# A change to a kernel

A Trainium2 kernel in raw Bass for eight cores. Each change is traced through the code before it is run; then its result is given, and at the end why.

## The inputs

From the reference program:

~~~python
D_MODEL = 1024
BATCH = 4
SEQ = 4096
DEPTH = 1
HEAD_DIM = 64
HEADS_PER_GROUP = D_MODEL // 128
ATT_GROUPS = ((128, 1), (512, 4), (2048, 16))
N_ATT_GROUPS = len(ATT_GROUPS)
N_ATT_HEADS = N_ATT_GROUPS * HEADS_PER_GROUP
ATT_WIDTH = N_ATT_HEADS * HEAD_DIM
ATT_OUT_WIDTH = HEADS_PER_GROUP * HEAD_DIM
ROT_DIM = HEAD_DIM // 4
ROPE_THETA = 500000.0
Q_BLOCK = 128
POOL_WINDOWS = (2, 4, 8, 16)
POOL_GROUPS = len(POOL_WINDOWS)
POOL_GROUP_WIDTH = D_MODEL // 8
POOL_WIDTH = POOL_GROUPS * POOL_GROUP_WIDTH
IN_WIDTH = 3 * ATT_WIDTH + POOL_WIDTH + 2 * D_MODEL
D_FF = -(-8 * D_MODEL // (3 * 256)) * 256
NORM_EPS = 1e-6
kernel_name = "hybrid_dilated_attn_pool_gated_block"
def setup_inputs(seed: int = 0) -> dict:
    key = jax.random.key(seed)
    ks = jax.random.split(key, 16)
    f32 = jnp.float32
    def dense(k, shape, fan_in):
        return jax.random.normal(k, shape, f32) * (fan_in ** -0.5)
    def gain(k, shape):
        return jnp.ones(shape, f32) + 0.02 * jax.random.normal(k, shape, f32)
    return {
        "x": jax.random.normal(ks[0], (BATCH, SEQ, D_MODEL), f32),
        "norm_mix": gain(ks[1], (DEPTH, D_MODEL)),
        "w_in": dense(ks[2], (DEPTH, D_MODEL, IN_WIDTH), D_MODEL),
        "w_pool_group": dense(ks[3], (DEPTH, POOL_GROUPS, POOL_GROUP_WIDTH, POOL_GROUP_WIDTH), POOL_GROUP_WIDTH),
        "pool_scale": gain(ks[4], (DEPTH, POOL_WIDTH)),
        "w_att_branch": dense(ks[5], (DEPTH, ATT_OUT_WIDTH, D_MODEL), ATT_OUT_WIDTH),
        "w_pool_branch": dense(ks[6], (DEPTH, POOL_WIDTH, D_MODEL), POOL_WIDTH),
        "w_out": dense(ks[7], (DEPTH, D_MODEL, D_MODEL), D_MODEL),
        "norm_ffn": gain(ks[8], (DEPTH, D_MODEL)),
        "w_ffn_gate": dense(ks[9], (DEPTH, D_MODEL, D_FF), D_MODEL),
        "w_ffn_up": dense(ks[10], (DEPTH, D_MODEL, D_FF), D_MODEL),
        "w_ffn_down": dense(ks[11], (DEPTH, D_FF, D_MODEL), D_FF),
        "norm_final": gain(ks[12], (D_MODEL,)),
    }
~~~

## The kernel

This version passes the check below. Parts that the changes do not touch are left out, as marked.

~~~python
import numpy as np
import concourse.bass as bass
import concourse.mybir as mybir
from concourse.bass_utils import run_bass_kernel_spmd
from contextlib import ExitStack
F32 = mybir.dt.float32
BF16 = mybir.dt.bfloat16
ALU = mybir.AluOpType
AF = mybir.ActivationFunctionType
D = 1024
S = 4096
NT = 2048
DFF = 2816
NJ = 22
EPS = 1e-6
# ... lines 16 to 25 stand in the diff
ACC = A0 + 14112
WP = A0 + 18208
PT = A0 + 21280
RP, RPS, RT1, RT2 = A0 + 22816, A0 + 23584, A0 + 24352, A0 + 24736
# ... lines 30 to 38 stand in the diff
class Tok:
    __slots__ = ("sem", "val")
    def __init__(self, sem, val):
        self.sem, self.val = sem, val
class DSem:
    def __init__(self, sem):
        self.sem, self.cnt = sem, 0
class Prog:
    ENGS = ("pe", "act", "dve", "pool", "sp")
    CE = ("pe", "act", "dve", "pool")
    def __init__(self, nc, es):
        self.nc, self.es = nc, es
        self.ops = {e: [] for e in self.ENGS}
        self.esem = {e: es.enter_context(nc.semaphore("es_" + e)) for e in self.CE}
        self.ecnt = {e: 0 for e in self.CE}
# ... lines 54 to 56 left out
    def dsem(self):
        self.nsem += 1
        return DSem(self.es.enter_context(self.nc.semaphore(f"ds{self.nsem}")))
    def _waits(self, eng, after):
        waits = []
        for t in after:
# ... lines 63 to 68 left out
            waits.append((t.sem, t.val))
        return waits
    def op(self, eng, fn, after=()):
        waits = self._waits(eng, after)
        self.ecnt[eng] += 1
        self.ops[eng].append((waits, fn, (self.esem[eng], 1)))
        return Tok(self.esem[eng], self.ecnt[eng])
    def dma(self, q, out, in_, ds, after=()):
        waits = self._waits(q, after)
        ds.cnt += 16
        self.ops[q].append((waits, lambda e: e.dma_start(out=out, in_=in_), (ds.sem, 16)))
        t = Tok(ds.sem, ds.cnt)
        self.dma_out.append(t)
        return t
    def wait(self, eng, after):
        waits = self._waits(eng, after)
        if waits:
            self.ops[eng].append((waits, None, None))
    def barrier(self):
        best = {}
        for t in self.dma_out:
            if id(t.sem) not in best or best[id(t.sem)].val < t.val:
                best[id(t.sem)] = t
        toks = [Tok(self.esem[e], self.ecnt[e]) for e in self.CE if self.ecnt[e] > 0] + list(best.values())
        self.dma_out = []
        for e in self.ENGS:
            self.wait(e, toks)
    def emit(self):
        with self.nc.Block() as block:
            for e, deco in (("pe", block.tensor), ("act", block.scalar), ("dve", block.vector),
                            ("pool", block.gpsimd), ("sp", block.sync)):
                ops = self.ops[e]
                def body(eng, ops=ops):
                    for waits, fn, inc in ops:
                        for s, v in waits:
                            eng.wait_ge(s, v)
                        if fn is not None:
                            ins = fn(eng)
                            if inc is not None:
                                ins.then_inc(inc[0], inc[1])
                deco(body)
# ... lines 110 to 126 left out
def build_program():
    nc = bass.Bass("TRN2", target_bir_lowering=False)
    dr = lambda n, s, k="ExternalInput": nc.dram_tensor(n, list(s), F32, kind=k).ap()
    T = dict(
        x=dr("x", [128, 8 * 4096]), w_in=dr("w_in", [128, 8 * 7168]), tab=dr("tab", [128, 7488]), cst=dr("cst", [128, 128]),
        msk=dr("msk", [128, 1024]), wpg=dr("wpg", [128, 512]), wab=dr("wab", [128, 4 * D]), wpb=dr("wpb", [128, 4 * D]),
        wout=dr("wout", [128, 8 * D]), wgu=dr("wgu", [128, 16 * DFF]), wd=dr("wd", [128, 8 * DFF]),
        oT=dr("oT", [D, NT], "ExternalOutput"),
        rin=nc.dram_tensor("rin", [2, 32 * 6144], BF16, kind="Internal").ap(),
        rout=nc.dram_tensor("rout", [2, 32 * 6144], BF16, kind="Internal").ap())
    with ExitStack() as es:
        P = Prog(nc, es)
# ... lines 139 to 141 left out
def _body(nc, es, P, T):
    x, w_in, tab, cst, msk, wpg, wab, wpb, wout, wgu, wd, oT, rin, rout = [
        T[k] for k in ("x", "w_in", "tab", "cst", "msk", "wpg", "wab", "wpb", "wout", "wgu", "wd", "oT", "rin", "rout")]
    nview = [0]
    def at(name, off, n, dt):
        return nc.alloc_sbuf_tensor_at(name, [128, n], dt, offset=BASE + 4 * off)[:, :]
    ps_s = es.enter_context(nc.psum_tensor("ps_s", [128, 1024], F32))
    ps_o = es.enter_context(nc.psum_tensor("ps_o", [128, 1024], F32))
    ps_p = es.enter_context(nc.psum_tensor("ps_p", [128, 2048], F32))
    PSB = [ps_s[:, 0:512], ps_s[:, 512:1024], ps_o[:, 0:512], ps_o[:, 512:1024]] + \
          [ps_p[:, 512 * i:512 * i + 512] for i in range(4)]
    def f32(name, off, n):
        nview[0] += 1
        return at(f"{name}{nview[0]}", off, n, F32)
    def bf(name, off, n):
        nview[0] += 1
        return at(f"{name}{nview[0]}", off, n, BF16)
    def mm(out, lhsT, rhs, start, stop, after=()):
        return P.op("pe", lambda e: e.matmul(out, lhsT=lhsT, rhs=rhs, start=start, stop=stop), after)
    def mmx(out, lhsT, rhs, start, stop, after=()):
        return P.op("pe", lambda e: e.matmul(out, lhsT=lhsT, rhs=rhs, start=start, stop=stop,
                                             skip_group_check=True), after)
    def act(out, in_, func, after=(), **kw):
        return P.op("act", lambda e: e.activation(out=out, in_=in_, func=func, **kw), after)
    def tt(out, in0, in1, op, after=()):
        return P.op("dve", lambda e: e.tensor_tensor(out=out, in0=in0, in1=in1, op=op), after)
    def stt(out, in0, scalar, in1, op0, op1, after=()):
        return P.op("dve", lambda e: e.scalar_tensor_tensor(out=out, in0=in0, scalar=scalar, in1=in1,
                                                            op0=op0, op1=op1), after)
    uth = at("uth", UT_H, 16384, BF16).rearrange("p (c t) -> p c t", c=8)
    uto = at("uto", UT_O, 16384, BF16).rearrange("p (c t) -> p c t", c=8)
    att = at("att", ATT, 8192, BF16).rearrange("p (c t) -> p c t", c=4)
    cstv = at("cst_s", CST, 128, F32)
    mskv = at("msk_s", MSK, 1024, BF16)
    onev = at("one_s", ONE, 128, BF16)
    tabv = at("tab_s", TABO, 7488, BF16)
    wpv = [at(f"wp{i}", o, 3072, BF16).rearrange("p (c n) -> p c n", c=8) for i, o in enumerate((WP, WP + 1536, WP2))]
    t_cst = P.dma("sp", cstv, cst, P.dsem())
    t_one = P.op("dve", lambda e: e.memset(onev, 1.0))
    def tile_of(w, o, c, n):
        return w[:, o:o + c * n].rearrange("p (c n) -> p c n", c=c)
    d_wp = [P.dsem() for _ in range(3)]
    d_tab = [P.dsem() for _ in range(3)]
    t_wp = [P.dma("pool", wpv[u], tile_of(w_in, 3072 * u, 8, 384), d_wp[u]) for u in range(2)]
    t_msk = P.dma("pool", mskv, msk, P.dsem())
    def load_tab(g, after):
        c = slice(TOFF[g], TOFF[g] + LQK[g] // 2)
        return P.dma("pool", tabv[:, c], tab[:, c], d_tab[g], after=after)
    bank_free = [None] * 4
    nbank = [0]
    def take_bank():
        k = nbank[0] % 4
        nbank[0] += 1
        return k, PSB[4 + k]
    xbuf = [at("xs0", ATT, 4096, F32), at("xs1", ACC, 4096, F32), at("xs2", QK_OFF[2], 4096, F32)]
    rsv = [at(f"rs{j}", NTMP + 512 * j, 512, F32) for j in range(2)]
    d_x = [P.dsem() for _ in PIECES]
    t_u = [None] * len(PIECES)
# ... lines 200 to 206 stand in the diff
    def squares(i):
        ts = []
        for c in range(8):
            o, p = u_of(i)[:, c, :], piece[i][:, c, :]
            ts.append(tt(o, p, p, ALU.mult, after=[t_ld[i]]) if i == 0 and c % 2 else
                      act(o, p, AF.Square, after=[t_ld[i]]))
        return ts
    def normalize(i, ts):
        n = PIECES[i][1]
        k, ps = take_bank()
        t = None
        for c in range(8):
            t = mm(ps[:, 0:n], onev, u_of(i)[:, c, :], c == 0, c == 7, after=[ts[c], t_one, bank_free[k]])
        r = rsv[i % 2][:, 0:n]
        t_ln = act(r, ps[:, 0:n], AF.Ln, after=[t, t_cst, t_u[i - 2] if i > 1 else None], scale=1.0 / D,
                   bias=cstv[:, 96:97])
        bank_free[k] = t_ln
        t = act(r, r, AF.Exp, after=[t_ln], scale=-0.5)
        for c in range(8):
            t_uc[i][c] = t_u[i] = stt(u_of(i)[:, c, :], piece[i][:, c, :], cstv[:, c:c + 1], r, ALU.mult, ALU.mult,
                                      after=[t])
    qk = [at(f"qk{g}", QK_OFF[g], LQK[g], BF16) for g in range(3)]
    vs = [at(f"v{g}", V_OFF[g], NBLK[g] * 192, BF16).rearrange("p (b k) -> p b k", k=192) for g in range(3)]
    acc = [at(f"acc{e}", ACC + 2048 * e, 2048, F32) for e in range(2)]
# ... lines 231 to 236 stand in the diff
        t_ones[g] = P.op("dve", lambda e: e.memset(vs[g][:, :, 64:128], 1.0), after)
    slot_free = [None] * 3
    t_v = [None] * 12
    t_rope = [None] * 12
    def qk_item(u, wcol, src, col, n, dst, d, i_src=None):
        def emit():
            k, ps = take_bank()
            t = None
            for c in range(8):
                t = mm(ps[:, 0:n], wpv[u % 3][:, c, wcol:wcol + 128], src[:, c, col:col + n], c == 0, c == 7,
                       after=[t_wp[u], bank_free[k], t_uc[i_src][c] if i_src is not None else None])
            bank_free[k] = act(dst, by_residue(ps[:, 0:n], d), AF.Copy, after=[t, slot_free[u % 3]])
        return emit
    def v_item(u, batch, i_src=None):
        g = u % 3
        d = GROUPS[g][1]
        def emit():
            k, ps = take_bank()
            t = None
            for i, (b, src, s0) in enumerate(batch):
                for c in range(8):
                    t = mm(ps[:, i * 128:(i + 1) * 128], src[:, c, s0:s0 + 127 * d + 1:d], wpv[u % 3][:, c, 256:384],
                           c == 0, c == 7, after=[t_wp[u], bank_free[k], t_uc[i_src][c] if i_src is not None else None])
            nb, b0 = len(batch), batch[0][0]
            by = batch[1][0] - b0 if nb > 1 else 1
            outv = vs[g][:, b0:b0 + by * (nb - 1) + 1:by, :].rearrange("p b (h k) -> p b h k", k=64)[:, :, 0:3:2, :]
            inv = ps[:, 0:nb * 128].rearrange("p (b h k) -> p b h k", b=nb, h=2)
            if u < 2:
                t_v[u] = bank_free[k] = P.op("dve", lambda e: e.tensor_copy(out=outv, in_=inv), [t, slot_free[g]])
            else:
                t_v[u] = bank_free[k] = act(outv, inv, AF.Copy, after=[t, slot_free[g]])
        return emit
    d_r = [P.dsem() for _ in range(4)]
    rope_free = [None]
    def rope_gather(u):
# ... lines 272 to 276 left out
        t_q = Tok(P.esem["act"], P.ecnt["act"])
        for e in range(2):
            t = P.dma("sp", rows[16 * e:16 * e + 16, :], qk[g][64 * e:64 * e + 16, :], d_r[0], after=[t_q])
        t2 = P.dma("sp", rp[:, 0:n // 4], fine, d_r[1], after=[t, rope_free[0]])
        for e in range(2):
            for h in range(2):
# ... lines 283 to 304 stand in the diff
        rope_free[0] = ts
    def v_blocks(g):
        d = GROUPS[g][1]
        blocks = []
        for b in range(16):
            r, qb = divmod(b, 16 // d)
            blocks.append((b, uto, r + 128 * d * qb))
        for r in range(d):
            blocks.append((16 + r, uth, 2048 - 128 * d + r))
        return blocks
    def own_item(u, typ, m, i_src=None):
        g = u % 3
        d = GROUPS[g][1]
        return qk_item(u, 128 * typ, uto, 512 * m, 512, own_dst(qk[g][:, 2048 * typ:2048 * typ + 2048], d, m), d, i_src)
# ... lines 319 to 333 left out
    s_free = [None]
    pt_free = [None] * 3
    o_free = [None, None]
    acc_t = [None, None]
    att_done = [None] * 4
    norm_q = []
    nstep = [0]
    pend = []
# ... lines 342 to 352 left out
    def scores(u, s):
# ... lines 354 to 357 left out
        for q, (b, pb) in enumerate(step_blocks(g, s)):
# ... lines 359 to 365 left out
        s_free[0] = t
        mk = mask_of(g, s)
        for e in range(2):
            pe_ = pts[i][:, 512 * e:512 * e + 512]
            t_m = tt(pe_, pe_, mk, ALU.mult, after=[t, t_msk])
        pend.append((u, s, i, t_m))
    def weighted(item):
        u, s, i, t_m = item
        g = u % 3
        sp = u // 3
        m = s // 2
        tl = None
        for q, (b, pb) in enumerate(step_blocks(g, s)):
            for e in range(2):
                c = 256 * (s % 2) + 128 * q
                o = ps_o[:, 512 * e + c:512 * e + c + 128]
                p0 = 512 * e + 256 * q
                mmx(o, vs[g][:, pb, 64 * e:64 * e + 128], pts[i][:, p0:p0 + 128], s % 2 == 0 and q == 0, False,
                    after=[t_m, t_v[u], t_ones[g], o_free[e]])
                tl = mmx(o, vs[g][:, b, 64 * e:64 * e + 128], pts[i][:, p0 + 128:p0 + 256], False,
                         s % 2 == 1 and q == 1)
        pt_free[i] = tl
        if s == 7:
            slot_free[g] = tl
        if s % 2 == 0:
            return
        for e in range(2):
            po = ps_o[:, 512 * e:512 * e + 512]
            av = chunk_view(acc[e], g, m)
            if g == 0:
                acc_t[e] = o_free[e] = act(av, po, AF.Copy, after=[tl, att_done[m]])
            else:
                acc_t[e] = o_free[e] = tt(av, chunk_cont(po, g), av, ALU.add, after=[tl, acc_t[e]])
        if u % 3 == 2 and m == 3:
            for c in range(4):
                norm_q.append((sp, c))
    def finish(sp, c):
        j = c % 2
        nt = ntm[j]
        cols = slice(512 * c, 512 * c + 512)
        den = [acc[0][64:128, cols], acc[1][0:64, cols]]
        t = None
        for e in range(2):
            t = act(nt[64 * e:64 * e + 64, :], den[e], AF.Ln, after=[acc_t[0], acc_t[1], nt_free[j]])
        t = act(nt, nt, AF.Exp, after=[t], scale=-1.0)
        for e in range(2):
            pr = slice(64 * e, 64 * e + 64)
            att_done[c] = tt(att[pr, sp, cols], acc[e][pr, cols], nt[pr, :], ALU.mult, after=[t])
        nt_free[j] = att_done[c]
    steps = [(u, s) for u in range(12) for s in range(8)]
# ... lines 416 to 422 stand in the diff
        if len(pend) > 2:
            weighted(pend.pop(0))
        if norm_q:
            finish(*norm_q.pop(0))
    def run(item, u_done=None):
        item()
# ... lines 429 to 436 stand in the diff
    def retire(u):
        while steps and steps[0][0] <= u:
            do_step()
        while pend and pend[0][0] <= u:
# ... lines 441 to 447 stand in the diff
    b0, b1, b2 = v_blocks(0), v_blocks(1), v_blocks(2)
    sq = [squares(0)]
    normalize(0, sq[0])
    t_ld.append(load_piece(3))
    sq.append(squares(1))
    for item in (halo_item(1, 0, 0), halo_item(0, 0, 0), v_item(1, b1[16:20], 0), v_item(0, b0[16:17], 0)):
        run(item)
# ... lines 455 to 467 stand in the diff
        m = i - 1
        todo = [own_item(0, 0, m, i), own_item(0, 1, m, i), own_item(1, 0, m, i), own_item(1, 1, m, i),
                v_item(0, b0[4 * m:4 * m + 4], i), v_item(1, b1[m:16:4], i)]
# ... lines 471 to 479 stand in the diff
    load_wp(4)
    far = [own_item(2, typ, m) for typ in range(2) for m in range(4)]
    far += [halo_item(2, 3), halo_item(2, 2, 5), halo_item(2, 1, 6), halo_item(2, 0, 7)]
    for k, item in enumerate(far):
        run(item, 2 if k == 11 else None)
        behind(k % 4, 5 + k // 4) if k < 8 else None
    att_done[:] = [t_u[7]] * 4
    for k in range(0, 32, 4):
        run(v_item(2, b2[k:k + 4]))
    load_wp(5)
    for u in range(3, 12):
        retire(u - 3)
        items, nqk = unit_items(u)
        for k, item in enumerate(items):
# ... lines 494 to 665 stand in the diff
            tg = 2 * pp + tl_
            return lambda c: ht[c][:, tg * 512:tg * 512 + 512]
        def fin(tl_, t_ex):
            tg = 2 * pp + tl_
            for c in range(8):
                st["t_ft"] = stt(ftv[:, c, tl_ * 512:tl_ * 512 + 512], ht[c][:, tg * 512:tg * 512 + 512],
                                 cstv[:, 8 + c:9 + c], rs2[tl_], ALU.mult, ALU.mult, after=[t_ex] + list(ft_after))
# ... lines 673 to 683 stand in the diff
        st = {}
        def src(tl_):
            tg = 2 * pp + tl_
            return lambda c: ht[c][:, tg * 512:tg * 512 + 512]
        def fin(tl_, t_ex):
            tg = 2 * pp + tl_
            cols = slice(tg * 512, tg * 512 + 512)
            for c in range(8):
                k = C["oi"] % 4
                C["oi"] += 1
                t_o = stt(ost[k], ht[c][:, cols], cstv[:, 16 + c:17 + c], rs2[tl_], ALU.mult, ALU.mult,
                          after=[t_ex, ostfree[k]])
                ostfree[k] = P.dma("sp", oT[c * 128:(c + 1) * 128, cols], ost[k], d_out[k], after=[t_o])
                out_toks.append(ostfree[k])
        def s0():
            st["ts"] = norm_a(src(0), all_toks())
        def s1():
            t_mm, t_ln, t_ex = norm_b(st["ts"], PSB[4], rs2[0])
# ... lines 702 to 704 left out
        def s2():
            t_mm, t_ln, t_ex = norm_b(st["ts"], PSB[5], rs2[1])
# ... lines 707 to 709 left out
    def c2(pp, t_ft, hooks):
        gufree = [[None, None], [None, None]]
        silfree = [None, None]
        it = 0
        for jb in range(11):
            if pp == 0 and jb == 0 and C.get("alt") is not None:
                wblk, t_w, i = C["alt"][0], C["alt"][1], None
            else:
# ... lines 718 to 720 left out
                t_w = P.dma("pool", wblk, tile_of(wgu, 4096 * jb, 8, 512), d_g[i], after=gfree[i])
# ... lines 722 to 740 left out
            if i is not None:
                gfree[i] = [Tok(P.esem["pe"], P.ecnt["pe"])]
            if jb in hooks:
                hooks[jb]()
    def c3(pp, hooks, stats=None):
        t_act = Tok(P.esem["dve"], P.ecnt["dve"])
# ... lines 747 to 753 left out
        it = 0
        for db in range(4):
            i = C["di"] % 2
            C["di"] += 1
            t_w = P.dma("pool", wdv[i], tile_of(wd, 5632 * db, NJ, 256), d_d[i], after=dfree[i])
            for dd in range(2):
                dc = 2 * db + dd
                for tl_ in range(2):
                    tg = 2 * pp + tl_
                    cols = slice(tg * 512, tg * 512 + 512)
# ... lines 764 to 767 left out
                    for j in range(NJ):
                        t = mm(PSB[4 + b][:], wdv[i][:, j, dd * 128:dd * 128 + 128], actt[:, j, lc], j == 0, j == NJ - 1,
                               after=[t_w, t_act, C["ofree2"][b]])
                    C["ofree2"][b] = tt(ht[dc][:, cols], PSB[4 + b][:], ht[dc][:, cols], ALU.add, after=[t])
                    if stats is not None:
                        k = stats["n"] % 8
                        stats["n"] += 1
                        t_sq = act(sq2[:, k, :], ht[dc][:, cols], AF.Square, after=[C["ofree2"][b], sq_free[k]])
                        spend.append((t_sq, k, tl_, dc))
                        if len(spend) > 2:
                            stat_mm()
            dfree[i] = [Tok(P.esem["pe"], P.ecnt["pe"])]
            if db in hooks:
# ... lines 781 to 792 stand in the diff
        for dc in range(8):
            b = it % 6
# ... lines 795 to 807 stand in the diff
    steps1[0]()
    c3(0, {0: steps1[1], 1: steps1[2]})
    steps4 = make_c4(0)
    steps4[0]()
    c2(1, st1["t_ft"], {0: steps4[1], 1: steps4[2]})
    t_pre = all_toks()
    fstats = dict(n=0, last=[None, None], pre=t_pre)
    P.wait("act", t_pre)
    c3(1, {}, stats=fstats)
    for tl_ in range(2):
        tg = 2 + tl_
        cols = slice(tg * 512, tg * 512 + 512)
        t_ln = act(rs2[tl_], PSB[tl_][:], AF.Ln, after=[fstats["last"][tl_], t_cst], scale=1.0 / D, bias=cstv[:, 96:97])
        t_ex = act(rs2[tl_], rs2[tl_], AF.Exp, after=[t_ln], scale=-0.5)
        for c in range(8):
            k16 = tl_ * 8 + c
# ... lines 824 to 830 stand in the diff
    best = {}
    for t_ in out_toks:
        if id(t_.sem) not in best or best[id(t_.sem)].val < t_.val:
            best[id(t_.sem)] = t_
    P.wait("sp", list(best.values()))
_NC_CACHE = {}
def _host_consts(hf):
    f32 = np.float32
    inv_freq = 500000.0 ** (-(np.arange(0, 16, 2, dtype=np.float64)) / 16.0)
    pos = np.concatenate([np.arange(2048) + (hf - 1) * 2048, np.arange(2048) + hf * 2048]).astype(np.float64)
    ang = pos[None, :] * inv_freq[:, None]
    cs, sn = np.cos(ang).astype(f32), np.sin(ang).astype(f32)
    tab = np.zeros((128, 7488), f32)
    for g, (_, d) in enumerate(GROUPS):
# ... lines 845 to 847 left out
        cols = np.concatenate([own, own, halo])
        n = len(cols) // 4
        for p in range(128):
            row, quarter = (p // 4) % 16, p % 4
            at = cols[quarter * n:quarter * n + n]
# ... lines 853 to 860 left out
def make_in_maps(x, norm_mix, w_in, w_pool_group, pool_scale, w_att_branch, w_pool_branch,
                 w_out, norm_ffn, w_ffn_gate, w_ffn_up, w_ffn_down, norm_final):
    f32 = np.float32
    x = np.asarray(x, f32)
    w_in0 = np.asarray(w_in, f32)[0]
    cols = []
    for sp in range(4):
        for g in range(3):
            for typ in range(3):
                base = typ * 1536 + g * 512 + sp * 128
                cols.append(np.arange(base, base + 128))
    def tiled(w, cols, n):
        k = w.shape[0] // 128
# ... lines 874 to 880 stand in the diff
    wgu = tiled(np.stack([wg, wu], axis=2).reshape(D, 2 * DFF), np.arange(2 * DFF), 512)
    wd = tiled(np.asarray(w_ffn_down, f32)[0], np.arange(D), 256)
    wpg = np.ascontiguousarray(np.asarray(w_pool_group, f32)[0].transpose(1, 0, 2).reshape(128, 512))
    wab = tiled(np.asarray(w_att_branch, f32)[0], np.arange(D), 128)
    wpb = tiled(np.asarray(w_pool_branch, f32)[0], np.arange(D), 128)
    wout = tiled(np.asarray(w_out, f32)[0], np.arange(D), 128)
    in_maps = []
    for c in range(8):
        b, hf = c // 2, c % 2
        xT = np.zeros((D, 4096), f32)
# ... lines 891 to 902 left out
        for gz in range(4):
# ... lines 904 to 923 left out
~~~

## The check

Each version is built for the chip and then run in the instruction-level simulator with its race detector on. The run must end, and the outputs must be finite and agree with the reference within bounds. A version can fail by a data race, a semaphore race, a deadlock, NaN or inf, wrong values, a read of memory that it has not written, or a refusal by the build. The simulator fills memory that was never written with NaN and refuses most reads of bytes that still belong to an earlier tile.

## Change 1, to the kernel above

~~~diff
--- before.py
+++ after.py
@@ -16,10 +16,8 @@
 GROUPS = ((128, 1), (512, 4), (2048, 16))
 NBLK = (17, 20, 32)
 BASE = 16512
-NW = 52512
 UT_H, UT_O, ATT = 0, 8192, 16384
 CST, MSK, ONE = 20480, 20608, 21120
-R = 21504
 A0 = 21248
 QK_OFF = (A0, A0 + 3744, A0 + 7968)
 V_OFF = (A0 + 2112, A0 + 6048, A0 + 11040)
@@ -30,9 +28,17 @@
 TABO = A0 + 25120
 NTMP = A0 + 28864
 WP2 = A0 + 29888
-POOLT, MERGED, TMPB = 29696, 33792, 41984
+RTD = A0 + 31424
+POOLT = (A0, A0 + 1024, A0 + 2048, WP2)
+MERGED, HT4, HT5 = A0 + 3744, A0 + 11936, A0 + 18208
+SIG, M12, RING = ACC, ACC + 2048, TABO
+WO = (A0 + 3072, A0 + 24352, A0 + 28192, A0 + 28704, A0 + 29216, A0 + 30912, A0 + 31424, MSK)
 ACTT, RS2 = 8192, 19456
-FT, WGU, WD, SQ2, SIL, OST = 29696, 33792, 39936, 46080, 48128, 49152
+FT, SQ2 = ACC, A0
+WGU = (RING, A0 + 3744, A0 + 5792)
+WD = (A0 + 7840, A0 + 28192)
+SIL = A0 + 10656
+OST = (A0 + 27168, A0 + 27680, A0 + 2048, A0 + 2560)
 LQK = (4224, 4608, 6144)
 TOFF = (0, 2112, 4416)
 PIECES = ((1536, 512), (2048, 512), (2560, 512), (3072, 512), (3584, 512), (1024, 512), (512, 512), (0, 512))
@@ -200,7 +206,7 @@
     t_uc = [[None] * 8 for _ in PIECES]
     piece = [xbuf[i % 3].rearrange("p (c t) -> p c t", c=8) for i in range(8)]
     def load_piece(i):
-        return P.dma("sp", piece[i], tile_of(x, 4096 * i, 8, 512), d_x[i], after=[t_u[i - 3]] if i > 2 else [])
+        return P.dma("sp" if i < 5 else "pool", piece[i], tile_of(x, 4096 * i, 8, 512), d_x[i], after=[t_u[i - 3]] if i > 2 else [])
     def u_of(i):
         t0, n = PIECES[i]
         return uth[:, :, t0:t0 + n] if t0 < 2048 else uto[:, :, t0 - 2048:t0 - 2048 + n]
@@ -231,6 +237,9 @@
     pts = [at(f"pt{i}", PT + 512 * i, 1024, BF16) for i in range(3)]
     rp, rps = at("rp", RP, 1536, BF16), at("rps", RPS, 1536, BF16)
     rt1, rt2 = at("rt1", RT1, 384, F32), at("rt2", RT2, 384, F32)
+    rtd = {0: (at("rtd0", RTD, 264, F32), at("rtd1", RTD + 264, 264, F32)),
+           11: (at("rtd2", TABO, 384, F32), at("rtd3", TABO + 384, 384, F32))}
+    rtd_free = [[]]
     ntm = [at(f"ntm{i}", NTMP + 512 * i, 512, F32) for i in range(2)]
     t_ones = [None] * 3
     def ones_of(g, after=()):
@@ -283,22 +292,26 @@
                 o, i = 64 * e + 32 * h, 64 * e + 32 - 32 * h
                 t2 = P.dma("sp", rps[o:o + 32, 0:n // 4], fine[i:i + 32, :], d_r[1])
         return t2
-    def gtt(out, in0, in1, op, after):
-        return P.op("pool", lambda e: e.tensor_tensor(out=out, in0=in0, in1=in1, op=op), after)
     def rope_turn(u, t_in):
         g = u % 3
         n = LQK[g]
         h = n // 16
-        t = None
+        both = u in (0, 11)
+        t = dict(pool=None, dve=None)
         for j in range(4):
+            en = "dve" if both and j > 1 else "pool"
+            a, b = (rt1, rt2) if en == "pool" else rtd[u]
+            def op(out, in0, in1, f, after):
+                return P.op(en, lambda e: e.tensor_tensor(out=out, in0=in0, in1=in1, op=f), after)
             c = slice(j * h, j * h + h)
             tc = tabv[:, TOFF[g] + j * h:TOFF[g] + j * h + h]
             tsn = tabv[:, TOFF[g] + n // 4 + j * h:TOFF[g] + n // 4 + j * h + h]
-            t1 = gtt(rt1[:, 0:h], rp[:, c], tc, ALU.mult, [t_in, t_tab[g], t])
-            t2 = gtt(rt2[:, 0:h], rps[:, c], tsn, ALU.mult, [t])
-            t = gtt(rp[:, c], rt1[:, 0:h], rt2[:, 0:h], ALU.add, [t1, t2])
+            t1 = op(a[:, 0:h], rp[:, c], tc, ALU.mult, [t_in, t_tab[g], t[en]] + rtd_free[0])
+            t2 = op(b[:, 0:h], rps[:, c], tsn, ALU.mult, [t[en]])
+            t[en] = op(rp[:, c], a[:, 0:h], b[:, 0:h], ALU.add, [t1, t2])
+        rtd_free[0] = [t["pool"]] if u == 10 else []
         s = rout[u % 2, 0:32 * n]
-        ts = P.dma("pool", s.rearrange("(p x) -> p x", x=n // 4), rp[:, 0:n // 4], d_r[2], after=[t])
+        ts = P.dma("pool", s.rearrange("(p x) -> p x", x=n // 4), rp[:, 0:n // 4], d_r[2], after=[t["pool"], t["dve"]])
         rows = s.rearrange("(q x) -> q x", x=n)
         for e in range(2):
             t_rope[u] = P.dma("pool", qk[g][64 * e:64 * e + 16, :], rows[16 * e:16 * e + 16, :], d_r[3], after=[ts])
@@ -416,7 +429,8 @@
     ready = [None] * 12
     n_item = [0]
     credit = [0.0]
-    RATE = 0.66
+    RATE = [0.66]
+    LAG = 15
     def do_step():
         u, s = steps.pop(0)
         scores(u, s)
@@ -429,8 +443,8 @@
         n_item[0] += 1
         if u_done is not None:
             rope_turn(u_done, rope_gather(u_done))
-            ready[u_done] = n_item[0] + 11
-        credit[0] = min(credit[0] + RATE, 1.5)
+            ready[u_done] = n_item[0] + LAG
+        credit[0] = min(credit[0] + RATE[0], 1.5)
         if credit[0] >= 1.0 and steps and ready[steps[0][0]] is not None and ready[steps[0][0]] <= n_item[0]:
             credit[0] -= 1.0
             do_step()
@@ -441,7 +455,9 @@
             weighted(pend.pop(0))
     def load_wp(u, after=None):
         t_wp.append(P.dma("pool", wpv[u % 3], tile_of(w_in, 3072 * u, 8, 384), d_wp[u % 3],
-                          after=[Tok(P.esem["pe"], P.ecnt["pe"])] if after is None else after))
+                          after=[Tok(P.esem["pe"], P.ecnt["pe"]), t_rope[u - 2], t_rope[u - 1]] if after is None else after))
+    zw = [at(f"zw{gz}", WP + 512 * gz, 1024, BF16).rearrange("p (c n) -> p c n", c=8) for gz in range(4)]
+    wpgv = at("wpgs", WP + 2048, 512, BF16)
     ones_of(0)
     ones_of(1)
     t_ld = [load_piece(i) for i in range(3)]
@@ -455,13 +471,14 @@
     normalize(1, sq[1])
     t_ld.append(load_piece(4))
     load_wp(2, [t_ld[3]])
-    t_tab = [load_tab(0, [t_ld[4]])]
+    t_tab = []
     sq.append(squares(2))
     def behind(k, i):
         if k == 1:
             normalize(i + 1, sq[i + 1])
             if i + 4 < 8:
                 t_ld.append(load_piece(i + 4))
+                t_tab.append(load_tab(i - 1, [t_ld[i + 3]]))
         if k == 3 and i + 2 < 8:
             sq.append(squares(i + 2))
     for i in range(1, 5):
@@ -471,9 +488,6 @@
         for k, item in enumerate(todo):
             run(item, {1: 0, 3: 1}.get(k) if i == 4 else None)
             behind(k, i)
-        if i == 2:
-            t_tab.append(load_tab(1, [t_ld[5]]))
-            t_tab.append(load_tab(2, [t_ld[6]]))
     slot_free[2] = t_u[5]
     ones_of(2, [t_u[5]])
     load_wp(3)
@@ -494,172 +508,189 @@
             run(item, u if k == nqk - 1 else None)
         if u + 3 < 12:
             load_wp(u + 3)
-    zw = at("zw", WP, 4096, BF16).rearrange("p (c n) -> p c n", c=8)
-    wpgv = at("wpgs", WP + 2048, 512, BF16)
-    d_b = P.dsem()
-    t_pe = Tok(P.esem["pe"], P.ecnt["pe"])
-    P.dma("pool", zw, tile_of(w_in, 36864, 8, 512), d_b, after=[t_pe])
-    t_zw = t_wpg = P.dma("pool", wpgv, wpg, d_b)
-    while steps:
-        do_step()
-    while pend:
-        weighted(pend.pop(0))
-    while norm_q:
-        finish(*norm_q.pop(0))
-    P.barrier()
-    ht = [f32("ht_", UT_H + c * 2048, 2048) if c < 4 else f32("ht_", R + (c - 4) * 2048, 2048) for c in range(8)]
-    d_h = P.dsem()
-    x_own = x[:, 4096:20480].rearrange("p (m c t) -> p m c t", m=4, c=8)
-    t_h = [None] * 8
-    for c in range(4, 8):
-        t_h[c] = P.dma("sp", ht[c].rearrange("p (m t) -> p m t", m=4), x_own[:, :, c, :], d_h)
-    poolt = bf("poolt_", POOLT, 4 * 2048).rearrange("p (c t) -> p c t", c=4)
-    merged = bf("merged_", MERGED, 8 * 2048).rearrange("p (c t) -> p c t", c=8)
-    pre = [bf("pre_", WP + 2304 + i * 256, 512) for i in range(4)]
-    o = WP + 3328
-    zbuf = [[f32("zbuf_", o + (2 * i + k) * 528, 528) for k in range(2)] for i in range(4)]; o += 4224
-    ta, tb = f32("ta_", o, 528), f32("ta_", o + 528, 528); o += 1056
-    t16 = f32("t16_", o, 16); o += 16
-    assert o <= NW
-    halo_tok = [None] * 4
-    psz_free = [None] * 4
+        if u == 9:
+            t_pe = Tok(P.esem["pe"], P.ecnt["pe"])
+            t_zw = [P.dma("pool", zw[gz], tile_of(w_in, 36864 + 1024 * gz, 8, 128), P.dsem(), after=[t_pe])
+                    for gz in range(3)]
+        if u == 10:
+            t_pe = Tok(P.esem["pe"], P.ecnt["pe"])
+            t_zw.append(P.dma("pool", zw[3], tile_of(w_in, 36864 + 3072, 8, 128), P.dsem(), after=[t_pe]))
+            t_wpg = P.dma("pool", wpgv, wpg, P.dsem())
+    zbuf = [[f32("zbuf_", (2 * i + k) * 528, 528) for k in range(2)] for i in range(4)]
+    tab2 = {"dve": [f32("ta_", 4224 + 528 * i, 528) for i in range(2)],
+            "pool": [f32("tp_", 5280 + 528 * i, 528) for i in range(2)]}
+    t16 = f32("t16_", 6336, 16)
+    pre = [bf("pre_", 6352 + i * 256, 512) for i in range(4)]
+    poolt = [bf("poolt_", POOLT[gz], 2048) for gz in range(4)]
+    t_it = Tok(P.esem["pe"], P.ecnt["pe"])
+    kh, psh = take_bank()
     for gz in range(4):
-        t = None
         for c in range(8):
-            t = mm(PSB[gz][:, 0:16], zw[:, c, gz * 128:(gz + 1) * 128], uth[:, c, 2032:2048], c == 0, c == 7,
-                   after=[t_zw])
-        halo_tok[gz] = act(zbuf[gz][0][:, 0:16], PSB[gz][:, 0:16], AF.Copy, after=[t])
-        psz_free[gz] = halo_tok[gz]
-    t_halo = Tok(P.esem["pe"], P.ecnt["pe"])
-    for c in range(4):
-        t_h[c] = P.dma("sp", ht[c].rearrange("p (m t) -> p m t", m=4), x_own[:, :, c, :], d_h, after=[t_halo])
-    t_h = [t_h[3]] * 8
+            t_halo = mm(psh[:, 16 * gz:16 * gz + 16], zw[gz][:, c, :], uth[:, c, 2032:2048], c == 0, c == 7,
+                        after=[t_zw[gz], bank_free[kh]])
+    halo_tok = [act(zbuf[gz][0][:, 0:16], psh[:, 16 * gz:16 * gz + 16], AF.Copy, after=[t_halo]) for gz in range(4)]
+    bank_free[kh] = halo_tok[3]
     pre_free = [None] * 4
-    ppfree = [None] * 4
     zb_free = [[None, None] for _ in range(4)]
+    tab_last = dict(dve=None, pool=None)
     b1_pend = []
-    tab_last = [None]
-    def b1_pool(item):
-        gz, cols, t_p = item
-        psp = PSB[4 + gz]
-        t_m = mm(psp[:], wpgv[:, gz * 128:(gz + 1) * 128], pre[gz], True, True,
-                 after=[t_p, t_wpg, ppfree[gz]])
-        pre_free[gz] = t_m
-        ppfree[gz] = act(poolt[:, gz, cols], psp[:], AF.Copy, after=[t_m], scale=cstv[:, 24 + gz:25 + gz])
-    for tg in range(4):
-        cols = slice(tg * 512, tg * 512 + 512)
-        kb = tg % 2
-        for gz in range(4):
-            psz = PSB[gz]
-            z = zbuf[gz][kb]
-            zn = zbuf[gz][1 - kb]
+    t_pl = [None]
+    def z_item(tg, gz):
+        def emit():
+            if len(b1_pend) > 3:
+                pool_mm()
+            cols = slice(tg * 512, tg * 512 + 512)
+            kb = tg % 2
+            z, zn = zbuf[gz][kb], zbuf[gz][1 - kb]
+            k, psz = take_bank()
             t = None
             for c in range(8):
-                t = mm(psz[:], zw[:, c, gz * 128:(gz + 1) * 128], uto[:, c, cols], c == 0, c == 7,
-                       after=[t_zw, psz_free[gz]])
+                t = mm(psz[:], zw[gz][:, c, :], uto[:, c, cols], c == 0, c == 7, after=[bank_free[k]])
             t_z = act(z[:, 16:528], psz[:], AF.Copy, after=[t, zb_free[gz][kb]])
-            psz_free[gz] = t_z
+            bank_free[k] = t_z
             t_hn = act(zn[:, 0:16], z[:, 512:528], AF.Copy, after=[t_z, zb_free[gz][1 - kb]])
-            w = 2 ** (gz + 1)
-            cur, lo, t_c = z, 0, t_z
-            bufs = [ta, tb]
-            sh = 1
+            en = "pool" if gz > 1 else "dve"
+            cur, lo, sh, t_c = z, 0, 1, t_z
             for lvl in range(gz + 1):
-                nxt = bufs[lvl % 2]
-                nlo = lo + sh
-                t_c = tt(nxt[:, nlo:528], cur[:, nlo:528], cur[:, nlo - sh:528 - sh], ALU.add,
-                         after=[t_c, halo_tok[gz], pre_free[gz], tab_last[0]] if lvl == 0 else [t_c])
+                nxt, nlo = tab2[en][lvl % 2], lo + sh
+                o, a, b = nxt[:, nlo:528], cur[:, nlo:528], cur[:, nlo - sh:528 - sh]
+                t_c = P.op(en, lambda e, o=o, a=a, b=b: e.tensor_tensor(out=o, in0=a, in1=b, op=ALU.add),
+                           [t_c, halo_tok[gz], tab_last[en]])
                 cur, lo = nxt, nlo
                 sh *= 2
-            t_p = stt(pre[gz], cur[:, 16:528], 1.0 / w, z[:, 16:528], ALU.mult, ALU.subtract,
+            t_p = stt(pre[gz], cur[:, 16:528], 1.0 / 2 ** (gz + 1), z[:, 16:528], ALU.mult, ALU.subtract,
                       after=[t_c, pre_free[gz]])
             if tg == 0:
                 t_f = tt(t16, cur[:, 16:32], cstv[:, 28 + gz * 16:28 + gz * 16 + 16], ALU.mult, after=[t_p])
                 t_p = tt(pre[gz][:, 0:16], t16, z[:, 16:32], ALU.subtract, after=[t_f])
             zb_free[gz][kb] = t_p
-            tab_last[0] = t_p
+            tab_last[en] = t_p
             halo_tok[gz] = t_hn
             b1_pend.append((gz, cols, t_p))
-            if len(b1_pend) > 2:
-                b1_pool(b1_pend.pop(0))
-    while b1_pend:
-        b1_pool(b1_pend.pop(0))
-    P.barrier()
-    o = TMPB
+        return emit
+    def pool_mm():
+        gz, cols, t_p = b1_pend.pop(0)
+        k, psp = take_bank()
+        pre_free[gz] = mm(psp[:], wpgv[:, gz * 128:(gz + 1) * 128], pre[gz], True, True,
+                          after=[t_p, t_wpg, bank_free[k]])
+        t_pl[0] = bank_free[k] = act(poolt[gz][:, cols], psp[:], AF.Copy, after=[pre_free[gz], t_it, slot_free[0]],
+                                     scale=cstv[:, 24 + gz:25 + gz])
+    merged = bf("merged_", MERGED, 8 * 2048).rearrange("p (c t) -> p c t", c=8)
     ring = []
     for i in range(2):
-        ga = bf("ga_", o, 1024).rearrange("p (c n) -> p c n", c=8); o += 512
-        gp = bf("gp_", o, 1024).rearrange("p (c n) -> p c n", c=8); o += 512
-        ab = bf("ab_", o, 512).rearrange("p (c n) -> p c n", c=4); o += 256
-        pb = bf("pb_", o, 512).rearrange("p (c n) -> p c n", c=4); o += 256
-        ring.append((ga, gp, ab, pb))
-    sig = [[f32("sig_", o + (2 * i + k) * 512, 512) for k in range(2)] for i in range(2)]; o += 2048
-    m12 = [[f32("m12_", o + (2 * i + k) * 512, 512) for k in range(2)] for i in range(2)]; o += 2048
-    d_r = [P.dsem(), P.dsem()]
-    rfree = [[], []]
+        o = RING + 1536 * i
+        ring.append((bf("ga_", o, 1024).rearrange("p (c n) -> p c n", c=8),
+                     bf("gp_", o + 512, 1024).rearrange("p (c n) -> p c n", c=8),
+                     bf("ab_", o + 1024, 512).rearrange("p (c n) -> p c n", c=4),
+                     bf("pb_", o + 1280, 512).rearrange("p (c n) -> p c n", c=4)))
+    sig = [[f32("sig_", SIG + (2 * i + k) * 512, 512) for k in range(2)] for i in range(2)]
+    m12 = [[f32("m12_", M12 + (2 * i + k) * 512, 512) for k in range(2)] for i in range(2)]
+    d_rg = [P.dsem(), P.dsem()]
+    t_ring = [None] * 8
+    def load_ring(dc, after):
+        i = dc % 2
+        ga, gp, ab, pb = ring[i]
+        P.dma("pool", ga, tile_of(w_in, 40960 + 2048 * dc, 8, 128), d_rg[i], after=after)
+        P.dma("pool", gp, tile_of(w_in, 40960 + 2048 * dc + 1024, 8, 128), d_rg[i])
+        P.dma("pool", ab, tile_of(wab, 512 * dc, 4, 128), d_rg[i])
+        t_ring[dc] = P.dma("pool", pb, tile_of(wpb, 512 * dc, 4, 128), d_rg[i])
+    t_rp = [Tok(P.esem["pool"], P.ecnt["pool"]), t_rope[11], Tok(P.esem["dve"], P.ecnt["dve"])]
+    load_ring(0, t_rp)
+    load_ring(1, t_rp)
+    RATE[0] = 0.95
+    for tg in range(4):
+        for gz in range(4):
+            run(z_item(tg, gz))
+    while steps:
+        do_step()
+        if b1_pend:
+            pool_mm()
+    while pend:
+        weighted(pend.pop(0))
+        if b1_pend:
+            pool_mm()
+    while b1_pend:
+        pool_mm()
+    while norm_q:
+        finish(*norm_q.pop(0))
+    def all_toks():
+        return [Tok(P.esem[e], P.ecnt[e]) for e in P.CE]
+    t_b1 = all_toks()
+    P.wait("sp", t_b1)
+    ht = [f32("ht_", (UT_H + c * 2048) if c < 4 else HT4 if c == 4 else HT5 + 2048 * (c - 5), 2048) for c in range(8)]
+    d_h = P.dsem()
+    x_own = x[:, 4096:20480].rearrange("p (m c t) -> p m c t", m=4, c=8)
+    t_h = [P.dma("sp", ht[c].rearrange("p (m t) -> p m t", m=4), x_own[:, :, c, :], d_h) for c in range(8)][7]
+    wo = [bf("wo_", WO[i], 1024).rearrange("p (c n) -> p c n", c=8) for i in range(8)]
+    P.wait("pool", t_b1)
+    t_wo = [P.dma("pool", wo[dc], tile_of(wout, 1024 * dc, 8, 128), P.dsem()) for dc in range(8)]
     sgfree = [None, None]
     mfree = [None, None]
-    pfree = [[None] * 4, [None] * 4]
-    it = 0
-    for dc in range(8):
-        i = dc % 2
-        ga, gp, ab, pb = ring[i]
-        P.dma("pool", ga, tile_of(w_in, 40960 + 2048 * dc, 8, 128), d_r[i], after=rfree[i])
-        P.dma("pool", gp, tile_of(w_in, 40960 + 2048 * dc + 1024, 8, 128), d_r[i])
-        P.dma("pool", ab, tile_of(wab, 512 * dc, 4, 128), d_r[i])
-        t_w = P.dma("pool", pb, tile_of(wpb, 512 * dc, 4, 128), d_r[i])
-        for tg in range(4):
-            cols = slice(tg * 512, tg * 512 + 512)
-            s = it % 2
-            it += 1
-            bA, bP, bYA, bYP = [PSB[4 * s + k] for k in range(4)]
-            tA = tP = tYA = tYP = None
-            for c in range(8):
-                tA = mm(bA[:], ga[:, c, :], uto[:, c, cols], c == 0, c == 7, after=[t_w, pfree[s][0]])
-            for c in range(8):
-                tP = mm(bP[:], gp[:, c, :], uto[:, c, cols], c == 0, c == 7, after=[pfree[s][1]])
-            for c in range(4):
-                tYA = mm(bYA[:], ab[:, c, :], att[:, c, cols], c == 0, c == 3, after=[pfree[s][2]])
-            for c in range(4):
-                tYP = mm(bYP[:], pb[:, c, :], poolt[:, c, cols], c == 0, c == 3, after=[pfree[s][3]])
-            t_sa = act(sig[s][0], bA[:], AF.Sigmoid, after=[tA, sgfree[s]])
-            t_sp = act(sig[s][1], bP[:], AF.Sigmoid, after=[tP, sgfree[s]])
-            pfree[s][0], pfree[s][1] = t_sa, t_sp
-            t_m1 = tt(m12[s][0], bYA[:], sig[s][0], ALU.mult, after=[tYA, t_sa, mfree[s]])
-            t_m2 = tt(m12[s][1], bYP[:], sig[s][1], ALU.mult, after=[tYP, t_sp, mfree[s]])
-            pfree[s][2], pfree[s][3] = t_m1, t_m2
-            sgfree[s] = t_m2
-            t_mg = tt(merged[:, dc, cols], m12[s][0], m12[s][1], ALU.add, after=[t_m1, t_m2])
-            mfree[s] = t_mg
-        rfree[i] = [Tok(P.esem["pe"], P.ecnt["pe"])]
-    P.barrier()
+    pfree = [[s_free[0], s_free[0], o_free[0], o_free[1]], list(bank_free)]
+    t_mg = {}
+    iters = [(dc, tg) for dc in range(8) for tg in range(4)]
+    def gates(it):
+        dc, tg = iters[it]
+        s = it % 2
+        ga, gp = ring[dc % 2][0:2]
+        cols = slice(tg * 512, tg * 512 + 512)
+        bA, bP = PSB[4 * s], PSB[4 * s + 1]
+        tA = tP = None
+        for c in range(8):
+            tA = mm(bA[:], ga[:, c, :], uto[:, c, cols], c == 0, c == 7, after=[t_ring[dc], pfree[s][0]])
+        for c in range(8):
+            tP = mm(bP[:], gp[:, c, :], uto[:, c, cols], c == 0, c == 7, after=[pfree[s][1]])
+        pfree[s][0] = act(sig[s][0], bA[:], AF.Sigmoid, after=[tA, sgfree[s], att_done[3]])
+        pfree[s][1] = act(sig[s][1], bP[:], AF.Sigmoid, after=[tP])
+    def branches(it):
+        dc, tg = iters[it]
+        s = it % 2
+        ab, pb = ring[dc % 2][2:4]
+        cols = slice(tg * 512, tg * 512 + 512)
+        bYA, bYP = PSB[4 * s + 2], PSB[4 * s + 3]
+        tYA = tYP = None
+        for c in range(4):
+            tYA = mm(bYA[:], ab[:, c, :], att[:, c, cols], c == 0, c == 3, after=[pfree[s][2], att_done[tg]])
+        for c in range(4):
+            tYP = mm(bYP[:], pb[:, c, :], poolt[c][:, cols], c == 0, c == 3, after=[pfree[s][3], t_pl[0]])
+        t_m1 = tt(m12[s][0], bYA[:], sig[s][0], ALU.mult, after=[tYA, pfree[s][0], mfree[s]])
+        t_m2 = tt(m12[s][1], bYP[:], sig[s][1], ALU.mult, after=[tYP, pfree[s][1]])
+        pfree[s][2], pfree[s][3] = t_m1, t_m2
+        sgfree[s] = t_m2
+        t_mg[tg] = mfree[s] = tt(merged[:, dc, cols], m12[s][0], m12[s][1], ALU.add, after=[t_m1, t_m2])
+    gates(0)
+    for it in range(32):
+        if it + 1 < 32:
+            gates(it + 1)
+        branches(it)
+        if it % 4 == 3 and it // 4 + 2 < 8:
+            load_ring(it // 4 + 2, [Tok(P.esem["pe"], P.ecnt["pe"])])
+    t_b2pe = Tok(P.esem["pe"], P.ecnt["pe"])
     actt = bf("actt_", ACTT, NJ * 1024).rearrange("p (j t) -> p j t", j=NJ)
     rs2 = [f32("rs2_", RS2, 512), f32("rs2_", RS2 + 512, 512)]
     ftv = bf("ftv_", FT, 8 * 1024).rearrange("p (c t) -> p c t", c=8)
-    wguv = [bf("wguv_", WGU + i * 2048, 4096).rearrange("p (c n) -> p c n", c=8) for i in range(3)]
-    wdv = [bf("wdv_", WD + i * 2816, 5632).rearrange("p (j n) -> p j n", j=NJ) for i in range(2)]
+    wguv = [bf("wguv_", o, 4096).rearrange("p (c n) -> p c n", c=8) for o in WGU]
+    wdv = [bf("wdv_", o, 5632).rearrange("p (j n) -> p j n", j=NJ) for o in WD]
     sq2 = bf("sq2_", SQ2, 4096).rearrange("p (c t) -> p c t", c=8)
     sil = [f32("sil_", SIL + i * 512, 512) for i in range(2)]
-    ost = [f32("ost_", OST + i * 512, 512) for i in range(4)]
+    ost = [f32("ost_", o, 512) for o in OST]
     d_g = [P.dsem() for _ in range(3)]
     d_d = [P.dsem() for _ in range(2)]
     d_out = [P.dsem() for _ in range(4)]
-    gfree = [[], [], []]
+    gfree = [[t_b2pe], [], []]
     dfree = [[], []]
     ostfree = [None] * 4
     out_toks = []
     C = dict(gi=0, di=0, oi=0, ofree2=[None] * 4)
     def norm_a(src_fn, after):
         return [act(sq2[:, c, :], src_fn(c), AF.Square, after=after) for c in range(8)]
-    def norm_b(ts, psb, rsv):
+    def norm_b(ts, psb, rsv, free=None):
         t = None
         for c in range(8):
-            t = mm(psb[:], onev, sq2[:, c, :], c == 0, c == 7, after=[ts[c], t_one])
+            t = mm(psb[:], onev, sq2[:, c, :], c == 0, c == 7, after=[ts[c], t_one, free])
         t_ln = act(rsv, psb[:], AF.Ln, after=[t, t_cst], scale=1.0 / D, bias=cstv[:, 96:97])
         t_ex = act(rsv, rsv, AF.Exp, after=[t_ln], scale=-0.5)
         return t, t_ln, t_ex
-    def all_toks():
-        return [Tok(P.esem[e], P.ecnt[e]) for e in ("pe", "act", "dve")]
     def make_c1(pp, first_after, ft_after):
         st = {}
         def src(tl_):
@@ -673,11 +704,11 @@
         def s0():
             st["ts"] = norm_a(src(0), first_after() if callable(first_after) else first_after)
         def s1():
-            t_mm, t_ln, t_ex = norm_b(st["ts"], PSB[0], rs2[0])
+            t_mm, t_ln, t_ex = norm_b(st["ts"], PSB[0], rs2[0], C.get("free01"))
             fin(0, t_ex)
             st["ts"] = norm_a(src(1), [t_mm, Tok(P.esem["dve"], P.ecnt["dve"])])
         def s2():
-            t_mm, t_ln, t_ex = norm_b(st["ts"], PSB[1], rs2[1])
+            t_mm, t_ln, t_ex = norm_b(st["ts"], PSB[1], rs2[1], C.get("free01"))
             fin(1, t_ex)
         return [s0, s1, s2], st
     def make_c4(pp):
@@ -781,12 +812,11 @@
                 hooks[db]()
         while spend:
             stat_mm()
-    wo = [bf("wo_", TMPB + i * 512, 1024).rearrange("p (c n) -> p c n", c=8) for i in range(8)]
-    t_wo = [P.dma("pool", wo[dc], tile_of(wout, 1024 * dc, 8, 128), P.dsem()) for dc in range(8)]
     wgu_alt = bf("wgu_alt_", ACTT + 18 * 512, 4096).rearrange("p (c n) -> p c n", c=8)
-    C["alt"] = (wgu_alt, P.dma("pool", wgu_alt, tile_of(wgu, 0, 8, 512), P.dsem()))
+    C["alt"] = (wgu_alt, P.dma("pool", wgu_alt, tile_of(wgu, 0, 8, 512), P.dsem(), after=[t_b2pe]))
+    C["free01"] = pfree[0][1]
     steps, st0 = make_c1(0, all_toks, [])
-    bfree = [None] * 6
+    bfree = pfree[0][2:4] + pfree[1]
     it = 0
     for tg in range(4):
         cols = slice(tg * 512, tg * 512 + 512)
@@ -795,13 +825,12 @@
             it += 1
             t = None
             for c in range(8):
-                t = mm(PSB[2 + b][:], wo[dc][:, c, :], merged[:, c, cols], c == 0, c == 7, after=[t_wo[dc], bfree[b]])
-            bfree[b] = tt(ht[dc][:, cols], PSB[2 + b][:], ht[dc][:, cols], ALU.add, after=[t, t_h[dc]])
+                t = mm(PSB[2 + b][:], wo[dc][:, c, :], merged[:, c, cols], c == 0, c == 7, after=[t_wo[dc], bfree[b], t_mg[tg]])
+            bfree[b] = tt(ht[dc][:, cols], PSB[2 + b][:], ht[dc][:, cols], ALU.add, after=[t, t_h])
         if tg < 3:
             steps[tg]()
     t_b3pe = Tok(P.esem["pe"], P.ecnt["pe"])
-    for i_ in range(3):
-        gfree[i_] = [t_b3pe]
+    gfree[1] = gfree[2] = [t_b3pe]
     c2(0, Tok(P.esem["dve"], P.ecnt["dve"]), {})
     t_c2pe = Tok(P.esem["pe"], P.ecnt["pe"])
     steps1, st1 = make_c1(1, all_toks(), [t_c2pe])
@@ -824,7 +853,7 @@
             if k16 < 4:
                 slot, dsem_, pre_ = ost[k16], d_out[k16], [ostfree[k16]]
             else:
-                slot, dsem_, pre_ = f32("ost_", WGU + (k16 - 4) * 512, 512), d_out[k16 % 4], []
+                slot, dsem_, pre_ = f32("ost_", WGU[(k16 - 4) // 4] + (k16 % 4) * 512, 512), d_out[k16 % 4], []
             t_o = stt(slot, ht[c][:, cols], cstv[:, 16 + c:17 + c], rs2[tl_], ALU.mult, ALU.mult,
                       after=[t_ex] + pre_)
             out_toks.append(P.dma("sp", oT[c * 128:(c + 1) * 128, cols], slot, dsem_, after=[t_o]))
@@ -874,7 +903,7 @@
         t = w[:, cols].reshape(k, 128, len(cols) // n, n).transpose(1, 2, 0, 3)
         return np.ascontiguousarray(t.reshape(128, -1))
     gate_cols = np.concatenate([np.arange(o + 128 * dc, o + 128 * dc + 128) for dc in range(8) for o in (5120, 6144)])
-    w_in_r = np.concatenate([tiled(w_in0, np.concatenate(cols), 384), tiled(w_in0, np.arange(4608, 5120), 512),
+    w_in_r = np.concatenate([tiled(w_in0, np.concatenate(cols), 384), tiled(w_in0, np.arange(4608, 5120), 128),
                              tiled(w_in0, gate_cols, 128)], axis=1)
     wg = np.asarray(w_ffn_gate, f32)[0].reshape(D, NJ, 128)
     wu = np.asarray(w_ffn_up, f32)[0].reshape(D, NJ, 128)
~~~

### Trace

1. The hunks in order:
 - Constants: new word map over A0 = 21248. RTD = A0+31424, POOLT, MERGED, HT4/HT5, SIG/M12, RING, WO, FT/SQ2, WGU, WD, SIL, OST all move.
 - `load_piece`: pieces 5 to 7 go to the pool queue.
 - `rtd`, `rtd_free` are added. `rope_turn` splits j = 2, 3 onto DVE for u = 0 and 11.
 - `LAG` becomes 15 and `RATE` a list. `load_wp` names two rope tokens in its `after` list.
 - `zw` becomes four tiles in WP, with `wpgv` at WP+2048. Table loads move into `behind`.
 - The loop tail loads zw after u = 9 and u = 10. The pool branch becomes `z_item`/`pool_mm`, interleaved with attention through `take_bank`; zbuf, tab2, t16 and pre move over uth.
 - The gate phase splits into `gates`/`branches`. Three barriers go, replaced by t_b1, t_b2pe, t_mg and pfree.
 - norm_b gets `free`. The output projection, final stores and host tiling of w_in (128) are adjusted.

2. Space. The highest end is `RTD + 264` plus 264: A0+31952 = 53200 words. 53200*4 + 16512 = 229312 bytes, against 224 KiB = 229376. It fits by 64 bytes, and BASE 16512 already lies above 16 KiB of DMA scratch. WO's A0+31424+512 ends lower.

3. Table loads. For i = 1, 2, 3, `behind` loads pieces 5, 6, 7, then tables 0, 1, 2 after t_ld[4], [5], [6], all already in the list. The first rope is at i = 4, so t_tab has three entries. Piece 5 waits on t_u[2], just set by normalize(2). No pool entry waits on a later pool entry.

4. Rope split. u = 0 has h = 264 and u = 11 has h = 384, matching the tiles. Is rtd2 at TABO still table data? Words 0..1056 hold group 0, last read by u = 9 on pool. At u = 11 the first DVE op waits `rtd_free`, u = 10's pool token; the counter passes u = 9's reads. The output DMA waits on both engines' tokens. rt1/rt2 reuse in the next unit passes through rope_free and t_in. The pool adds write columns j = 0, 1 and the DVE adds j = 2, 3, so no overlap.

5. zw. After u = 9, zw 0..2 land in WP..WP+1536, slot 0, with a PE token past unit 9. After u = 10, zw3 and wpgv land in WP+1536..2304, slot 1. Unit 11 uses WP2. The halo matmuls wait `t_zw[gz]`, and z matmuls follow on PE. Host tiles of 128 columns hold 1024 words each, matching 36864+1024*gz; the gates still start at 40960.

6. zbuf over uth. The halo reads uth columns 2032..2047 of every chunk, at words 1016..1024 of each 1024, inside zbuf. Could gz = 0's copy overwrite what gz = 3 must read? The loop issues all 32 matmuls first, and every copy waits the final t_halo. All later writes go through t_z of later matmuls. The four halo groups share one bank in disjoint columns, each complete before the next start; the Trainium skill's PSUM page says a start clears bits, not data, so finished columns survive.

7. z pipeline. At item 4 (tg = 1, gz = 0) b1_pend has 4 entries, so item 0 is popped, setting pre_free[0] before the stt that rewrites pre[0]. tg = 1's halo write to zbuf[gz][0][0:16] waits zb_free from tg = 0. tab2 pairs are per engine, guarded by tab_last. Is t16 shared by gz = 1 and gz = 2 without order? gz = 2's t_f waits its own stt, a later count on the DVE semaphore, so gz = 1's read has finished. GpSimd touches only SBUF here, and each level waits on the previous one.

8. poolt over QK0/V0. `slot_free[0]` is taken when pool_mm is emitted; is it unit 9's by then? The body of unit_items is left out; the visible projections suggest about 14, 14, 20 items. Unit 9's rope comes near its item 9, so LAG makes it ready near item 10 of unit 10. Eight steps at 0.66 take about 12 items, ending near item 8 or 9 of unit 11. Unit 10 becomes ready near item 10; two of its steps push unit 9's s = 7 out of pend, by about item 13 of 20. The first pool_mm is at the fifth z item. So the token is unit 9's, with margin of a dozen items. poolt[3] in WP2 waits t_it.

9. ring. RING covers TABO..TABO+3072. t_rp carries pool, rope 11 and DVE tokens, so the tables and rtd2/rtd3 are finished with. load_ring(2) comes at it = 3 with a PE token past gates and branches of dc = 0. t_ring[2] is set before gates(8).

10. Gate phase. pfree[0] = s_free, s_free, o_free pair covers PSB 0..3; pfree[1] = bank_free covers PSB 4..7. gates(it+1) changes only the other half, so branches(it) reads its own sigmoid tokens. sig lies over acc[0]: the first sigmoid waits att_done[3], the last finish. m12 over acc[1] follows that sigmoid. merged over QK1/V1/QK2 is written only after PE results later than all attention matmuls; its end A0+11936 meets HT4 exactly.

11. Removed barriers. SP and pool each wait t_b1 before the ht and wo loads. ht over RP/RPS: rope DMAs were waited on by unit 11's scores, whose full waits are left out, and t_rp also carries t_rope[11] on pool. HT5 ends at A0+24352, where WO[1] begins. wo in MSK stops at ONE. wgu_alt in the ATT area waits t_b2pe. rs2 there follows later PE work.

12. Later phases. bfree = pfree[0][2:4] + pfree[1] matches PSB 2..7; free01 covers PSB 0 and 1. t_mg[tg] is the dc = 7 token. SQ2 over poolt waits all_toks, now pool included. WGU slots 1 and 2 over merged wait t_b3pe; slot 0 in RING needs only t_b2pe. WD has no wait of its own, but the in-order pool queue waited t_b3pe earlier in c2, after which merged and wo are dead. The final stores use WGU[0..2] with offsets 0..1536 after t_ex. No overlap is left.

13. Forecast. The riskiest access is the poolt write over QK0/V0, closed by `slot_free[0]` holding unit 9's token at emission, which the item count supports. The tight SBUF end closes by 64 bytes. No fault was found; a pass is expected.

Verdict before the run: it passes the check (chance of passing: 83 in 100).

### Result

The version passed the check. It also gave the right result on a Trainium2 chip.

## Why change 1 passed

A near version failed with a data race:

~~~text
RaceCondition: Single-core race (core 0)
WRITE(pre_14_97) without proper synchronization with prior op READ(pre_14_97) which is PE instruction #4697, but this WRITE is only synchronized with PE instructions through #4696.
Prior Instruction I-5301 :  PE Matmult out=[dt.float32@ps_p_set+1024:[[2048, 128], [1, 512]]] in=[dt.bfloat16@pre_14_97_set:[[512, 128], [1, 512]], dt.bfloat16@wpgs_83_set:[[512, 128], [1, 128]]] start_tensor_calc=True stop_tensor_calc=True tile_size=(128, 128) tile_position=(0, 0)  update:S[es_pe]++1
[cut]
~~~

From that version to this one:

~~~diff
--- before.py
+++ after.py
@@ -538,4 +538,6 @@
     def z_item(tg, gz):
         def emit():
+            if len(b1_pend) > 3:
+                pool_mm()
             cols = slice(tg * 512, tg * 512 + 512)
             kb = tg % 2
@@ -566,6 +568,4 @@
             halo_tok[gz] = t_hn
             b1_pend.append((gz, cols, t_p))
-            if len(b1_pend) > 4:
-                pool_mm()
         return emit
     def pool_mm():
~~~

The easiest place to break is the reuse of `pre[gz]`. One buffer per `gz` is filled by the `stt` in `z_item` and read four items later by the matmul in `pool_mm`. The `stt` waits on `pre_free[gz]`, a token that exists only once that matmul has been emitted.

Here `if len(b1_pend) > 3: pool_mm()` runs first in `emit`. At item 4 the list holds items 0 to 3, so item 0 is popped and `pre_free[0]` is set before item 4's `stt` takes it. Every later item n likewise pops n-4, which has the same `gz`.

The near version popped after the append, at `> 4`. Item 4 then took `pre_free[0]` as `None`, and items 8 and 12 took the token of a matmul one round too old. By the order of the view names, `pre_14` is likely `pre[0]`, and the unnamed WRITE likely its `stt`. PE #4696 is likely the item's last z matmul, covered through `t_z`; #4697 is the pool matmul emitted right after it.

The deciding rule comes from the code: a wait covers only tokens that exist when it is emitted. The message confirms it.

The trace in hindsight. Step 7 decided it: "item 0 is popped, setting pre_free[0] before the stt".

Step 6 is false in "inside zbuf": zbuf ends at word 4224, while chunks 4 to 7 put their halo words at 5112, 6136, 7160 and 8184. The first three lie in `tab2` and `pre`; the last is in no new buffer. Its closing order still holds.

Step 10 is false in "merged over QK1/V1/QK2": merged ends at A0+11936 and V2 starts at A0+11040, so 896 words of V2 are covered too.

Step 12's "WD has no wait of its own" holds only for the first two loads; later ones wait `dfree[i]`.

Step 8's item counts were a guess, since `unit_items` is left out; steps 11 and 12 also lean on left-out lines. The pass shows no fault there.

To carry over. When a deferred consumer is emitted from a list and its token guards reuse of a buffer, check by item number that the consumer is emitted before the next writer takes that token, not merely that the writer names it.
